# A change to a kernel

A Trainium2 kernel in raw Bass. Each change is traced through the code before it is run; then its result is given, and at the end why.

## The inputs

From the reference program:

~~~python
D_MODEL = 1024
BATCH = 1
SEQ = 1024
DEPTH = 2
GRID_W = 64
CTX_LEN = 256
HEAD_DIM = 64
ROPE_THETA = 10000.0
ROPE_PAIRS_PER_AXIS = HEAD_DIM // 4
QBLOCK = 128
WINDOW = 128
A_HEADS = 8
A_KV_HEADS = 2
B_HEADS = 4
B_V_DIM = 2 * HEAD_DIM
C_HEADS = 8
C_KV_HEADS = 2
N_BRANCHES = 3
A_WIDTH = A_HEADS * HEAD_DIM
B_WIDTH = B_HEADS * B_V_DIM
C_WIDTH = C_HEADS * HEAD_DIM
Q_SIZES = (A_HEADS * HEAD_DIM, B_HEADS * 2 * HEAD_DIM, C_HEADS * HEAD_DIM, N_BRANCHES * D_MODEL)
KV_SIZES = (A_KV_HEADS * HEAD_DIM, A_KV_HEADS * HEAD_DIM, B_HEADS * 2 * HEAD_DIM, B_HEADS * B_V_DIM,
            C_KV_HEADS * HEAD_DIM, C_KV_HEADS * HEAD_DIM)
Q_COLS = sum(Q_SIZES)
IN_COLS = Q_COLS + sum(KV_SIZES)
N_GROUPS = 4
EXPERTS_PER_GROUP = 8
N_EXPERTS = N_GROUPS * EXPERTS_PER_GROUP
TOP_K = 2
EXPERT_HIDDEN = D_MODEL // 2
N_MOD = 6
EPS = 1e-6
NEG_INF = -1e30
kernel_name = "hybrid_diffusion_backbone_ctx_prefix"
~~~

The reference program's inputs, by name, type and shape:

~~~text
x: float32 [1, 1024, 1024]
c: float32 [1, 1024]
ctx: float32 [1, 256, 1024]
c_ctx: float32 [1024]
w_ada: float32 [2, 1024, 6144]
b_ada: float32 [2, 6144]
w_in: float32 [2, 1024, 6144]
a_qnorm: float32 [2, 64]
a_knorm: float32 [2, 64]
b_qnorm: float32 [2, 64]
b_knorm: float32 [2, 64]
c_qnorm: float32 [2, 64]
c_knorm: float32 [2, 64]
lambda_q1: float32 [2, 64]
lambda_k1: float32 [2, 64]
lambda_q2: float32 [2, 64]
lambda_k2: float32 [2, 64]
b_subln: float32 [2, 128]
c_sink: float32 [2, 8]
w_branch_a: float32 [2, 512, 1024]
w_branch_b: float32 [2, 512, 1024]
w_branch_c: float32 [2, 512, 1024]
w_out: float32 [2, 1024, 1024]
w_router_group: float32 [2, 1024, 4]
w_router_expert: float32 [2, 1024, 32]
w_exp_gate: float32 [2, 32, 1024, 512]
w_exp_up: float32 [2, 32, 1024, 512]
w_exp_down: float32 [2, 32, 512, 1024]
~~~

## The kernel

This version passes the check below. Parts that the changes do not touch are left out, as marked.

~~~python
from collections import namedtuple
from contextlib import ExitStack
import math
import numpy as np
import concourse.bass as bass
from concourse import mybir
P = 128
F32 = mybir.dt.float32
F32R = mybir.dt.float32r
BF16 = mybir.dt.bfloat16
I32 = mybir.dt.int32
U32 = mybir.dt.uint32
ALU = mybir.AluOpType
ACT = mybir.ActivationFunctionType
AX = mybir.AxisListType
ds = bass.ds
DEPTH, D, SEQ, CTX = 2, 1024, 1024, 256
T = SEQ + CTX
NT, NL = T // P, SEQ // P
KD = D // P
HD = 64
N_MOD = 6
EPS = 1e-6
NEG = -1e30
GRID_W, THETA = 64, 10000.0
A_Q, B_Q, C_Q, GATES = 0, 512, 1024, 1536
A_K, A_V, B_K, B_V, C_K, C_V = 4608, 4736, 4864, 5376, 5888, 6016
HALF = 256
# ... lines 29 to 31 left out
NG, EG, NE, EH = 4, 8, 32, 512
MAX_JOBS = (2 * T // P + NE) // 2 * 2
Y_COLS = 3 * 512
class Event:
    def __init__(self, sem, slots=0, unit=1):
        self.sem, self.slots, self.unit = sem, slots, unit
    def done(self, g):
        return (g + (1 + self.slots)) * self.unit
    def free(self, g):
        return (g + 1) * self.unit
    def credit(self, eng):
        eng.sem_inc(self.sem, self.slots * self.unit)
def later(g, lag):
    return not isinstance(g, int) or g >= lag
def take_waits(eng, taken):
    eng.sem_inc(taken.sem, 1)
class Stage:
# ... lines 49 to 56 left out
    def ps(self, name, shape, ctx=None):
        return (ctx or self.ctx).enter_context(self.nc.psum_tensor(f"{self.name}_{name}", shape, F32))
# ... lines 59 to 64 left out
    def dma(self, name, slots=0):
        return Event(self.sem(name), slots, 16)
# ... lines 67 to 77 left out
def stage_modulation(nc, io, scr):
    GROUPS, STRIPS, RING = DEPTH * N_MOD * D // 2048, 4, 12
    with Stage(nc, "modulation") as st:
# ... lines 81 to 85 left out
        acc = [st.ps(f"mod_acc{b}", [P, 512]) for b in range(2)]
# ... lines 87 to 91 left out
        add = st.event("mod_bias_added")
# ... lines 93 to 155 left out
def stage_project(nc, io, scr, l, nq):
    with Stage(nc, f"project{l}") as st:
        ident = st.sb("ident", [P, P])
        hT = st.sb("hT", [P, 2, KD, T], F32R)
        with ExitStack() as inner:
            project_heads(nc, io, scr, l, nq, st, inner, ident, hT)
def project_heads(nc, io, scr, l, nq, st, inner, ident, hT):
# ... lines 163 to 165 left out
    w_split = [sb(f"w_split{b}", [P, 2, KD, HALF], F32R) for b in range(2)]
    table = sb("rope_table", [P, 6, NL + 1, 2, HD])
    rope = sb("rope", [P, NL + 1, 2, HD])
    gain = sb("gains", [P, 6, HD])
    square = [sb(f"square{b}", [P, HALF]) for b in range(2)]
# ... lines 171 to 177 left out
    stat = sb("head_stat", [P, 2, 4, 4])
# ... lines 179 to 184 left out
    const_in, rows_in = st.dma("ident_loaded"), st.dma("mod_rows_loaded")
# ... lines 186 to 189 left out
    acc = [st.ps(f"proj_acc{b}", [P, 512], inner) for b in range(4)]
    turn = [st.ps(f"turn_acc{b}", [P, 512], inner) for b in range(2)]
# ... lines 192 to 194 left out
    mm, sq, ss, ms, rt, rs = (st.event("projected"), st.event("head_squares"), st.event("head_sums"),
# ... lines 196 to 199 left out
    tr, ev, v_ev = st.event("head_transposed"), st.event("head_staged"), st.event("values_staged")
# ... lines 201 to 239 left out
    with nc.Block() as block:
# ... lines 241 to 310 left out
        def _(act):
# ... lines 312 to 329 left out
            def norm(t):
                b = t % 2
                act.wait_ge(x_in[t % RING].sem, x_in[t % RING].done(t // RING))
                act.activation(x_square[:, :], xh[t % RING][:, :], ACT.Square,
                               accum_out=n_stat[:, b, 0:1]).then_inc(nsq.sem, 1)
                act.wait_ge(nms.sem, nms.done(t))
                act.activation(n_stat[:, b, 2:3], n_stat[:, b, 1:2], ACT.Sqrt).then_inc(nrt.sem, 1)
# ... lines 337 to 382 left out
        def _(dve):
# ... lines 384 to 394 left out
            def norm(t):
                b, x = t % 2, xh[t % RING]
                if t == 0 or t == NL:
                    dve.wait_ge(rows_in.sem, rows_in.done(2 * (t // NL) + 1))
                    dve.tensor_scalar(rows[:, 1, :], rows[:, 1, :], 1.0, None, ALU.add).then_inc(plus1.sem, 1)
                    dve.wait_ge(plus1.sem, plus1.done(t // NL))
                dve.wait_ge(nsq.sem, nsq.done(t))
                dve.tensor_scalar(n_stat[:, b, 1:2], n_stat[:, b, 0:1], 1.0 / D, EPS, ALU.mult, ALU.add
                                  ).then_inc(nms.sem, 1)
                dve.wait_ge(nrt.sem, nrt.done(t))
                dve.reciprocal(n_stat[:, b, 3:4], n_stat[:, b, 2:3]).then_inc(nrs.sem, 1)
                dve.wait_ge(nrs.sem, nrs.done(t))
                dve.scalar_tensor_tensor(out=x[:, :], in0=x[:, :], scalar=n_stat[:, b, 3:4],
                                         in1=rows[:, 1, :], op0=ALU.mult, op1=ALU.mult).then_inc(nsc.sem, 1)
                dve.wait_ge(nsc.sem, nsc.done(t))
                dve.tensor_tensor(x[:, :], x[:, :], rows[:, 0, :], ALU.add).then_inc(nhd.sem, 1)
            def norm_lo(t):
                dve.wait_ge(nhi.sem, nhi.done(t))
                to = hT[:, :, :, t * P:(t + 1) * P]
# ... lines 414 to 572 left out
def attend_gqa(nc, io, scr, l, nq, st, shared, banded, first=None, before_it=None):
# ... lines 574 to 576 left out
    ident, keys, queries, values, probs, probsT, out, stat, scores, acc = (
# ... lines 578 to 581 left out
    qk, mx, nb, ex, tr, ca, cv, pv, sm, rc, yd = (st.event(f"{tag}_{n}") for n in (
        "scores_done", "row_max", "bias_ready", "exp_done", "probs_transposed", "copied_by_act", "copied_by_dve",
        "values_summed", "denominator", "reciprocal", "out_ready"))
    const_in = shared.const_in
# ... lines 586 to 621 left out
    def loads(sp):
        def load(i, b):
# ... lines 624 to 638 left out
            sp.dma_start(values[b][:, :, :], scr["v"].rearrange("(t p) n -> p t n", p=P)[
                :, :, ds(v_col + (i // 2) * HD, HD)]).then_inc(v_in[b].sem, 16)
        def store(i, b):
            sp.wait_ge(yd.sem, yd.done(i * NS + (b + 1) * nq - 1))
            sp.dma_start(scr["y"][0:nq * P, :].rearrange("(t p) n -> p t n", p=P)[
                :, :, ds(y_col + (i * 2 + b) * HD, HD)], out[b][:, :, :]).then_inc(y_out[b].sem, 16)
        return load, store
    def sync_first(sp):
        load, _ = loads(sp)
        if banded:
            sp.dma_start(band[:, :, :], io["k_band"]).then_inc(band_in.sem, 16)
            sp.dma_start(sink[:, :], io["c_sink"][l].partition_broadcast(P)).then_inc(band_in.sem, 16)
# ... lines 651 to 669 left out
    def tensor(pe):
        def transposes(i, s):
# ... lines 672 to 675 left out
            m.then_inc(tr.sem, 1)
# ... lines 677 to 714 left out
        else:
            pe.wait_ge(const_in.sem, const_in.done(0))
# ... lines 717 to 720 left out
    def scalar(act):
        def copy_out(i, s):
            g, b, n = i * NS + s, s % 2, steps[s].by_act
            act.wait_ge(tr.sem, tr.done(g))
# ... lines 725 to 728 left out
        def body(i):
            for s in range(NS):
# ... lines 731 to 735 left out
                if later(g, 2):
                    act.wait_ge(tr.sem, tr.done(g - 2))
# ... lines 738 to 746 left out
    def vector(dve):
        def copy_out(i, s):
# ... lines 749 to 751 left out
            dve.wait_ge(tr.sem, tr.done(g))
# ... lines 753 to 756 left out
        def finish(i, s):
# ... lines 758 to 764 left out
            dve.reciprocal(stat[:, k, 3:4], stat[:, k, total:total + 1]).then_inc(rc.sem, 1)
# ... lines 766 to 773 left out
        def body(i):
            for s in range(NS):
                g, b, k, sx = i * NS + s, s % 2, s % 4, steps[s]
                dve.wait_ge(qk.sem, qk.done(g))
                dve.tensor_reduce(stat[:, k, 0:1], scores[b][:, sx.cols], AX.X, ALU.max).then_inc(mx.sem, 1)
# ... lines 779 to 792 left out
        if banded:
            dve.wait_ge(band_in.sem, band_in.done(1))
            dve.tensor_copy(ident_r[:, :], ident[:, :]).then_inc(const_split.sem, 1)
            dve.tensor_copy(band_r[:, :, :], band[:, :, :]).then_inc(const_split.sem, 1)
            dve.tensor_scalar(neg_sink[:, :], sink[:, :], -1.0, None, ALU.mult).then_inc(const_split.sem, 1)
# ... lines 798 to 805 left out
def attend_b(nc, io, scr, l, nq, st, shared, before_it):
    NH, VD = 4, 2 * HD
    ident = shared.ident
# ... lines 809 to 813 left out
    p1 = [st.sb(f"p1_{b}", [P, T]) for b in range(2)]
# ... lines 815 to 818 left out
    stat = st.sb("b_stat", [P, 2, 12])
    scores, acc = shared.scores, shared.acc
# ... lines 821 to 827 left out
    lm, cf, df, tr, ca, pv, rc, yd = (
# ... lines 829 to 842 left out
    def loads(sp):
        def load_kv(n, par, prev):
            if prev is not None:
                sp.wait_ge(qk[1].sem, qk[1].done(prev * nq + nq - 1))
            for half in range(2):
                for rep in range(2):
                    for c in range(2):
                        sp.dma_start(keys[rep * HD:(rep + 1) * HD, ds(par, 1), c, half, :].rearrange(
                                         "p o n -> p (o n)").bitcast(F32),
                                     scr["qk"][ds(n * 2 + (SLOT_BK + c), 1), half * HD:(half + 1) * HD, :
                                               ].rearrange("o p n -> (o p) n")).then_inc(k_in.sem, 16)
            if prev is not None:
# ... lines 855 to 858 left out
        def load_q(n, half):
            a, b = (0, nq // 2 * P) if half == 0 else (nq // 2 * P, nq * P)
            if not isinstance(n, int) or n > 0:
# ... lines 862 to 870 left out
    def sync_first(sp):
        load_kv, load_q, _ = loads(sp)
        y_out.credit(sp)
        for j, name in enumerate(("lambda_q1", "lambda_q2", "lambda_k1", "lambda_k2")):
            sp.dma_start(lam_in[:, j, :], io[name][l].partition_broadcast(P)).then_inc(lam_ld.sem, 16)
# ... lines 876 to 892 left out
    def tensor(pe):
        def transposes(n, s):
# ... lines 895 to 897 left out
            if not isinstance(g, int) or g < NH * nq - 1:
# ... lines 899 to 901 left out
            for j in range(sx.n):
                m = pe.transpose(scores[1 - b][:, j * P:(j + 1) * P], p0[b][:, j * P:(j + 1) * P], ident[:, :])
            m.then_inc(tr.sem, 1)
        def sum_values(n, s):
# ... lines 906 to 911 left out
            for j, kt in enumerate(sx.tiles):
                v = values[:, ds(n % 2, 1), kt, :].rearrange("p o n -> p (o n)")
                m = pe.matmul(acc[b][:, 0:VD], probsT[b][:, j, :], v, start=(j == 0), stop=(j == sx.n - 1))
# ... lines 915 to 947 left out
    def scalar(act):
        def copy_out(n, s):
            g, b, w = n * nq + s, s % 2, steps[s].n
            act.wait_ge(tr.sem, tr.done(g))
            if later(g, 2):
                act.wait_ge(pv.sem, pv.done(g - 2))
            act.copy(probsT[b][:, 0:w, :], scores[1 - b][:, 0:w * P].rearrange("p (j n) -> p j n", n=P)
                     ).then_inc(ca.sem, 1)
        def exps(n, s, c, to):
            g, k, sx = n * nq + s, s % 2, steps[s]
            act.wait_ge(nb[c].sem, nb[c].done(g))
            act.activation(to[:, 0:sx.n * P], scores[(s + c) % 2][:, sx.cols], ACT.Exp, scale=SCORE_SCALE,
                           bias=stat[:, k, 2 + c:3 + c], accum_out=stat[:, k, 4 + c:5 + c]
                           ).then_inc(ex[c].sem, 1)
        def body(n):
            for s in range(nq):
                g = n * nq + s
                if later(g, 2):
                    act.wait_ge(tr.sem, tr.done(g - 2))
# ... lines 967 to 970 left out
                exps(n, s, 1, p1[s % 2])
# ... lines 972 to 978 left out
    def vector(dve):
        def row_max(n, s, c):
            g, k, sx = n * nq + s, s % 2, steps[s]
            dve.wait_ge(qk[c].sem, qk[c].done(g))
            dve.tensor_reduce(stat[:, k, c:c + 1], scores[(s + c) % 2][:, sx.cols], AX.X, ALU.max).then_inc(mx[c].sem, 1)
            dve.wait_ge(mx[c].sem, mx[c].done(g))
            dve.tensor_scalar(stat[:, k, 2 + c:3 + c], stat[:, k, c:c + 1], -SCORE_SCALE, None, ALU.mult
                              ).then_inc(nb[c].sem, 1)
        def coefficients(n, s):
# ... lines 988 to 990 left out
            dve.reciprocal(stat[:, k, 6:7], stat[:, k, 5:6]).then_inc(cf.sem, 1)
            if later(g, 2):
                dve.wait_ge(yd.sem, yd.done(g - 2))
            dve.reciprocal(stat[:, k, 8:9], stat[:, k, 4:5]).then_inc(cf.sem, 1)
            dve.wait_ge(cf.sem, cf.done(g * 3))
            dve.tensor_scalar(stat[:, k, 7:8], stat[:, k, 4:5], stat[:, k, 6:7], lam[:, 5:6],
                              ALU.mult, ALU.mult).then_inc(cf.sem, 1)
            w = steps[s].n // 2 * P
            dve.wait_ge(cf.sem, cf.done(g * 3 + 2))
            dve.scalar_tensor_tensor(out=p0[k][:, 0:w], in0=p1[k][:, 0:w], scalar=stat[:, k, 7:8],
                                     in1=p0[k][:, 0:w], op0=ALU.mult, op1=ALU.add).then_inc(dd.sem, 1)
        def finish(n, s):
            g, b = n * nq + s, s % 2
            dve.wait_ge(pv.sem, pv.done(g))
            if s == 0:
                dve.wait_ge(y_out.sem, y_out.free(n))
            dve.tensor_scalar(out[:, ds(n % 2, 1), s, :].rearrange("p o n -> p (o n)"), acc[b][:, 0:VD],
                              stat[:, b, 8:9], None, ALU.mult).then_inc(yd.sem, 1)
# ... lines 1009 to 1019 left out
        dve.tensor_tensor(lam_mul[:, :, :], lam_in[:, 0:2, :], lam_in[:, 2:4, :], ALU.mult).then_inc(lm.sem, 1)
        dve.wait_ge(lm.sem, lm.done(0))
        dve.tensor_reduce(lam[:, 0:2], lam_mul[:, :, :], AX.X, ALU.add).then_inc(lm.sem, 1)
        dve.wait_ge(lm.sem, lm.done(2))
        dve.tensor_tensor(lam[:, 4:5], lam[:, 3:4], lam[:, 2:3], ALU.subtract).then_inc(lm.sem, 1)
        dve.wait_ge(lm.sem, lm.done(3))
        dve.tensor_scalar(lam[:, 5:6], lam[:, 4:5], -lambda_init(l), None, ALU.add).then_inc(lm.sem, 1)
        dve.wait_ge(lm.sem, lm.done(4))
        heads(dve, body)
        coefficients(NH - 1, nq - 1)
        finish(NH - 1, nq - 2)
        finish(NH - 1, nq - 1)
    def gpsimd(pool):
        def body(n):
            for s in range(nq):
# ... lines 1035 to 1041 stand in the diff
                                   ).then_inc(df.sem, 1)
        heads(pool, body)
    return Attention(sync_first, sync, sync_last, tensor, scalar, vector, gpsimd, qk, pv, yd, NH * nq - 1, y_out)
def stage_attend(nc, io, scr, l, nq):
    with Stage(nc, f"attend{l}") as st:
        shared = AttentionBuffers(
            st.dma("constants_loaded"), st.sb("ident", [P, P]), [st.sb(f"keys{b}", [P, 2, T], F32R) for b in range(2)],
            [st.sb(f"queries{b}", [P, T], F32R) for b in range(2)], [st.sb(f"values{b}", [P, NT, HD]) for b in range(2)],
            [st.sb(f"probs{b}", [P, T]) for b in range(2)], [st.sb(f"probsT{b}", [P, NT, P]) for b in range(2)],
            [st.sb(f"out{b}", [P, nq, HD]) for b in range(2)], st.sb("stat", [P, 4, 8]),
            [st.ps(f"scores{b}", [P, 1536]) for b in range(2)], [st.ps(f"out_acc{b}", [P, 512]) for b in range(2)])
        a = attend_gqa(nc, io, scr, l, nq, st, shared, False)
        b = attend_b(nc, io, scr, l, nq, st, shared, a)
        c = attend_gqa(nc, io, scr, l, nq, st, shared, True, first=a, before_it=b)
        with nc.Block() as block:
            @block.sync
            def _(sp):
                sp.dma_start(shared.ident[:, :], io["k_ident"]).then_inc(shared.const_in.sem, 16)
# ... lines 1060 to 1083 left out
def stage_merge(nc, io, scr, l, nq):
    KB = 4
    YK = 3 * KB
    KU = KD + KB
    chunks = [(0, 4), (4, 4)] + ([(8, 2)] if nq > NL else [])
    UC = 3 * KD
    with Stage(nc, f"merge{l}") as st:
        ident = st.sb("ident", [P, P])
        hT = st.sb("hT", [P, 2, KD, 512], F32R)
        yT = st.sb("yT", [P, 2, YK, 512], F32R)
        y = [st.sb(f"y{i}", [P, Y_COLS]) for i in range(4)]
        gain = st.sb("subln_gain", [P, 2 * HD])
        square = st.sb("square", [P, 512])
        stat = st.sb("stat", [P, 4, 4])
        w_raw = [st.sb(f"w_raw{b}", [P, KU, P]) for b in range(3)]
        w_split = [st.sb(f"w_split{b}", [P, 2, KU, P], F32R) for b in range(3)]
        gate = [st.sb(f"gate{b}", [P, 512]) for b in range(3)]
        part = st.sb("part", [P, 512])
# ... lines 1102 to 1108 stand in the diff
            "b_squares", "b_sums", "b_mean_squares", "b_roots", "b_rstd", "b_normed", "b_scaled"))
        g1, tr, yh, yl = (st.event(n) for n in ("gain_scaled", "y_transposed", "yT_hi", "yT_lo"))
        wh, wl, mg, mb, sg, pt, sm, mh, ml = (st.event(n) for n in (
            "w_hi", "w_lo", "gate_products", "branch_products", "gate_ready", "gated_branch", "branch_added",
            "m_hi", "m_lo"))
        i_of, n_tiles = [], 0
# ... lines 1115 to 1120 stand in the diff
                body(c, f)
            body(c, KD - 1)
        def unit(c, f, b):
            return (f + c * KD) * 3 + b
        def ahead(c, f, b, n):
            b += n
            f, b = f + b // 3, b % 3
            if isinstance(f, int) and f >= KD:
                c, f = c + 1, f - KD
            return c, f, b
        with nc.Block() as block:
            @block.sync
            def _(sp):
                def load_w(c, f, b):
                    if c < len(chunks):
                        if later(unit(c, f, b), 3):
                            sp.wait_ge(wl.sem, wl.done(unit(c, f, b) - 3))
# ... lines 1138 to 1168 stand in the diff
            def _(act):
                def split(c, f, b):
                    if c < len(chunks):
                        act.wait_ge(w_in[b].sem, w_in[b].done(f + c * KD))
# ... lines 1173 to 1213 stand in the diff
                def split(c, f, b):
                    if c < len(chunks):
# ... lines 1216 to 1253 stand in the diff
                            if not isinstance(f, int) or f + c * KD > 0:
                                dve.wait_ge(ml.sem, ml.done(f + c * KD - 1))
                            dve.tensor_tensor(m_sum[:, 0:w], gate[b][:, 0:w], acc[:, 3 + b, 0:w], ALU.mult
                                              ).then_inc(pt.sem, 1)
                            continue
                        dve.tensor_tensor(part[:, 0:w], gate[b][:, 0:w], acc[:, 3 + b, 0:w], ALU.mult
                                          ).then_inc(pt.sem, 1)
                        dve.wait_ge(pt.sem, pt.done(u))
                        dve.tensor_tensor(m_sum[:, 0:w], m_sum[:, 0:w], part[:, 0:w], ALU.add).then_inc(sm.sem, 1)
                        dve.wait_ge(sm.sem, sm.done((f + c * KD) * 2 + b - 1))
                    dve.wait_ge(mh.sem, mh.done(f + c * KD))
# ... lines 1265 to 1310 stand in the diff
N_SMALL = C_JOB + MAX_JOBS
def stage_experts(nc, io, scr, l, nq, out):
    with Stage(nc, f"experts{l}") as st:
        logits = st.sb("logits", [P, nq, N_ROUTE])
        row_of = st.sb("row_of", [P, 2, nq], I32)
        weight = st.sb("weight", [P, 2, nq])
        jobs = st.sb("jobs", [1, MAX_JOBS], I32)
        more_pairs = st.sb("more_pairs", [1, 1], I32)
        ident = st.sb("ident", [P, P])
        with ExitStack() as inner:
            output_and_route(nc, io, scr, l, nq, st, inner, ident, logits)
        with ExitStack() as weights:
            raw = [st.sb(f"raw_{n}", [P, 2, 2048], F32, weights) for n in ("gate", "up", "down")]
            raw_in = [[st.dma(f"raw_{n}{half}_loaded") for half in range(2)] for n in ("gate", "up", "down")]
            with ExitStack() as inner:
                deal_rows(nc, io, scr, l, nq, st, inner, logits, row_of, weight, jobs, more_pairs, raw, raw_in)
            with ExitStack() as inner:
                run_experts(nc, io, scr, l, nq, st, inner, ident, jobs, more_pairs, raw, raw_in)
        with ExitStack() as inner:
            combine(nc, io, scr, l, nq, st, inner, row_of, weight, out)
def output_and_route(nc, io, scr, l, nq, st, inner, ident, logits):
# ... lines 1332 to 1342 left out
    hT = [sb(f"hT_tile{b}", [P, KD, P]) for b in range(2)]
    square = sb("square", [P, D])
    stat = sb("norm_stat", [P, 2, 4])
    acc = [st.ps(f"out_acc{b}", [P, D], inner) for b in range(2)]
    acc_t = st.ps("hT_acc", [P, D], inner)
    lg = [st.ps(f"logit_acc{b}", [P, 512], inner) for b in range(2)]
    const_in, rows_in = st.dma("router_loaded"), st.dma("mod_rows_loaded")
    w_in = [st.dma(f"w_loaded{b}") for b in range(RAW)]
    m_in, x_in = ([st.dma(f"{n}{b}") for b in range(2)] for n in ("mT_loaded", "x_loaded"))
    x1_out = [st.dma(f"x1_stored{b}") for b in range(2)]
    h_out = [st.pool_dma(f"h2_stored{b}") for b in range(2)]
    wh, wl, mm, gd, ad = (st.event(n) for n in ("w_hi", "w_lo", "out_products", "out_gated", "x1_ready"))
    sq, ms, rt, rs, plus1, sc, hd, tr, cp, lm, lc = (st.event(n) for n in (
# ... lines 1356 to 1363 left out
    with nc.Block() as block:
        @block.sync
        def _(sp):
# ... lines 1367 to 1379 left out
            for k in range(KD):
                if later(k, RAW):
                    sp.wait_ge(wl.sem, wl.done(k - RAW))
# ... lines 1383 to 1385 left out
            sp.dma_start(ident[:, :], io["k_ident"]).then_inc(const_in.sem, 16)
            sp.dma_start(wr[:, :, :], io["w_router"][l]).then_inc(const_in.sem, 16)
# ... lines 1388 to 1405 left out
        def _(act):
            def copy(t, b):
                act.wait_ge(tr.sem, tr.done(t))
                if later(t, 2):
                    act.wait_ge(lm.sem, lm.done(t - 2))
                act.copy(hT[b][:, :, :], acc_t[:, :].rearrange("p (k n) -> p k n", k=KD)).then_inc(cp.sem, 1)
            def body(p, who):
                for b in range(2):
                    t = p * 2 + b
                    if not isinstance(t, int) or t > 0:
                        copy(t - 1, 1 - b)
                    act.wait_ge(ad.sem, ad.done(t))
                    act.dma_start(scr["x1"][ds(t * P, P), :], o[b][:, :]).then_inc(x1_out[b].sem, 16)
                    act.activation(square[:, :], o[b][:, :], ACT.Square,
                                   accum_out=stat[:, b, 0:1]).then_inc(sq.sem, 1)
                    act.wait_ge(ms.sem, ms.done(t))
                    act.activation(stat[:, b, 2:3], stat[:, b, 1:2], ACT.Sqrt).then_inc(rt.sem, 1)
            for k in range(KD):
                act.wait_ge(w_in[k % RAW].sem, w_in[k % RAW].done(k // RAW))
                act.copy(w[:, 0, k, :], w_raw[k % RAW][:, :]).then_inc(wh.sem, 1)
            pairs(act, body)
            copy(nq - 1, 1)
# ... lines 1428 to 1430 left out
        def _(dve):
# ... lines 1432 to 1435 left out
            def body(p, who):
                for b in range(2):
# ... lines 1438 to 1441 left out
                    dve.tensor_tensor(o[b][:, :], acc[b][:, :], gate[:, who, :], ALU.mult).then_inc(gd.sem, 1)
                    dve.wait_ge(gd.sem, gd.done(t))
                    dve.wait_ge(x_in[b].sem, x_in[b].done(p))
                    dve.tensor_tensor(o[b][:, :], o[b][:, :], x[b][:, :], ALU.add).then_inc(ad.sem, 1)
                    dve.wait_ge(sq.sem, sq.done(t))
                    dve.tensor_scalar(stat[:, b, 1:2], stat[:, b, 0:1], 1.0 / D, EPS, ALU.mult, ALU.add
                                      ).then_inc(ms.sem, 1)
                    dve.wait_ge(rt.sem, rt.done(t))
                    dve.reciprocal(stat[:, b, 3:4], stat[:, b, 2:3]).then_inc(rs.sem, 1)
                    dve.wait_ge(rs.sem, rs.done(t))
                    if later(t, 2):
                        dve.wait_ge(tr.sem, tr.done(t - 2))
                    if later(p, 1):
                        dve.wait_ge(h_out[b].sem, h_out[b].done(p - 1))
                    dve.scalar_tensor_tensor(out=h[b][:, :], in0=o[b][:, :], scalar=stat[:, b, 3:4],
                                             in1=scale[:, who, :], op0=ALU.mult, op1=ALU.mult).then_inc(sc.sem, 1)
                    dve.wait_ge(sc.sem, sc.done(t))
                    dve.tensor_tensor(h[b][:, :], h[b][:, :], shift[:, who, :], ALU.add).then_inc(hd.sem, 1)
                    if later(t, 2):
                        take(t - 2, b)
            for k in range(KD):
                dve.wait_ge(wh.sem, wh.done(k))
                dve.tensor_tensor(w[:, 1, k, :], w_raw[k % RAW][:, :], w[:, 0, k, :].bitcast(F32), ALU.subtract
                                  ).then_inc(wl.sem, 1)
            dve.wait_ge(rows_in.sem, rows_in.done(2))
            dve.tensor_scalar(scale[:, :, :], scale[:, :, :], 1.0, None, ALU.add).then_inc(plus1.sem, 1)
# ... lines 1468 to 1472 left out
        def _(pe):
            PASSES = ((0, 0), (0, 1), (1, 0))
            def first_output():
                pe.wait_ge(m_in[0].sem, m_in[0].done(1))
                for k in range(KD):
                    pe.wait_ge(wl.sem, wl.done(k))
                    for hf in range(D // 512):
                        for i, (a, c) in enumerate(PASSES):
                            m = pe.matmul(acc[0][:, hf * 512:(hf + 1) * 512], mT[0][:, a, k, :],
# ... lines 1482 to 1484 left out
            def output(p, b):
# ... lines 1486 to 1489 left out
                for hf in range(D // 512):
                    for i, (a, c) in enumerate(PASSES):
                        for k in range(KD):
                            m = pe.matmul(acc[b][:, hf * 512:(hf + 1) * 512], mT[b][:, a, k, :],
# ... lines 1494 to 1496 left out
            def transposes(t, b):
# ... lines 1498 to 1502 left out
                m.then_inc(tr.sem, 1)
# ... lines 1504 to 1510 left out
            def body(p, who):
                for b in range(2):
# ... lines 1513 to 1517 left out
                    if isinstance(t, int) and t == 1:
                        pe.wait_ge(const_in.sem, const_in.done(1))
# ... lines 1520 to 1532 left out
def deal_rows(nc, io, scr, l, nq, st, inner, logits, row_of, weight, jobs, more_pairs, raw, raw_in):
# ... lines 1534 to 1554 left out
    acc = st.ps("rank_acc", [P, nq + 1, NE], inner)
# ... lines 1556 to 1678 left out
def run_experts(nc, io, scr, l, nq, st, inner, ident, jobs, more_pairs, raw, raw_in):
    def sb(name, shape, dt=F32):
        return st.sb(name, shape, dt, inner)
    HK = EH // P
    GATE, UP, DOWN = range(3)
    PASSES = ((0, 0), (1, 0), (0, 1))
    lo, hi = NE // 2, MAX_JOBS // 2
# ... lines 1686 to 1691 left out
    hT = sb("hiddenT", [P, 2, HK, P], F32R)
# ... lines 1693 to 1720 left out
    with nc.Block() as block:
# ... lines 1722 to 1740 left out
        def _(pool):
# ... lines 1742 to 1754 left out
            def body(i, last):
                for b in range(2):
# ... lines 1757 to 1761 left out
                    pool.tensor_tensor(w[DOWN][:, 1, 1, :], raw[DOWN][:, 1, :], w[DOWN][:, 0, 1, :].bitcast(F32),
                                       ALU.subtract).then_inc(w_lo_pool.sem, 1)
# ... lines 1764 to 1900 left out
def combine(nc, io, scr, l, nq, st, inner, row_of, weight, out):
    SLOTS = 4
# ... lines 1903 to 1907 left out
    y_in = [[st.pool_dma(f"y{c}_gathered{b}") for b in range(SLOTS)] for c in range(2)]
# ... lines 1909 to 1978 left out
def laid_out(inputs):
    cols = [np.asarray(inputs["c"]).reshape(KD, P).T, np.asarray(inputs["c_ctx"]).reshape(KD, P).T]
    w = np.asarray(inputs["w_in"])
    order = [w[:, :, a:a + n] for a, n in ((A_Q, 512), (B_Q, 512), (C_Q, 512), (B_K, 512), (A_K, P), (C_K, P),
# ... lines 1983 to 1991 left out
def build(nc, io, out, upto=99):
    scr = {n: nc.dram_tensor(n, list(s), dt).ap() for n, s, dt in (
        ("mod", (DEPTH, 2, N_MOD * D), F32),
        ("hT", (2, P, KD, T), F32),
        ("qk", (QK_SLOTS, P, T), F32),
        ("v", (T, V_COLS), F32),
        ("y", (T, Y_COLS), F32),
# ... lines 1999 to 2026 left out
    arrays, io = {}, {}
# ... lines 2028 to 2030 left out
        io[name] = nc.dram_tensor(f"in_{name}_dram", a.shape, mybir.dt.from_np(a.dtype), kind="ExternalInput").ap()
# ... lines 2032 to 2035 left out
~~~

## The check

Each version is built for the chip and then run in the instruction-level simulator with its race detector on. The run must end, and the outputs must be finite and agree with the reference within bounds. A version can fail by a data race, a semaphore race, a deadlock, NaN or inf, wrong values, a read of memory that it has not written, or a refusal by the build. The simulator fills memory that was never written with NaN and refuses most reads of bytes that still belong to an earlier tile.

## Change 1, to the kernel above

~~~diff
--- before.py
+++ after.py
@@ -1035,7 +1035,7 @@
                 g, k, a, w = n * nq + s, s % 2, steps[s].n // 2 * P, steps[s].n * P
                 pool.wait_ge(cf.sem, cf.done(g * 3 + 2))
                 take_waits(pool, taken)
-                pool.tensor_scalar(p1[k][:, a:w], p1[k][:, a:w], stat[:, k, 7:8], None, ALU.mult
+                pool.tensor_tensor(p1[k][:, a:w], p1[k][:, a:w], stat[:, k, 7:8].to_broadcast([P, w - a]), ALU.mult
                                    ).then_inc(p1_scaled.sem, 1)
                 pool.wait_ge(p1_scaled.sem, p1_scaled.done(g))
                 pool.tensor_tensor(p0[k][:, a:w], p0[k][:, a:w], p1[k][:, a:w], ALU.add
@@ -1102,7 +1102,10 @@
         m_sum = st.sb("m_sum", [P, 512])
         m_split = st.sb("m_split", [P, 2, 512], F32R)
         acc = st.ps("acc", [P, 6, 512])
-        const_in, h_in, m_out = st.dma("constants_loaded"), st.dma("hT_loaded"), st.dma("mT_stored")
+        turn = [st.ps(f"turn_acc{b}", [P, 512]) for b in range(2)]
+        const_in, m_out = st.dma("constants_loaded"), st.dma("mT_stored")
+        h_in = [st.dma(f"hT_{n}_loaded") for n in ("hi", "lo")]
+        gain_in = st.dma("gain_loaded")
         y_in = [st.dma(f"y_loaded{i}") for i in range(4)]
         w_in = [st.dma(f"w_loaded{b}") for b in range(3)]
         sq, ss, ms, rt, rs, nr, gn = (st.event(n) for n in (
@@ -1115,6 +1118,10 @@
         for _, n in chunks:
             i_of.append(n_tiles)
             n_tiles += n
+        def pieces(c):
+            n = chunks[c][1]
+            order = [(i, j) for i in range(n) for j in (0, 2)] + [(i, 1) for i in range(n)]
+            return [(i_of[c] * 3 + q, i, j) for q, (i, j) in enumerate(order)]
         def units(eng, c, body):
             body(c, 0)
             with eng.Fori(1, KD - 1) as f:
@@ -1138,31 +1145,41 @@
                         sp.dma_start(w_raw[b][:, :, :].rearrange("p k n -> p (k n)"),
                                      io["w_merge"][l][ds(f, 1), b, :, :, :].rearrange("o p k n -> p (o k n)")
                                      ).then_inc(w_in[b].sem, 16)
-                def load_tokens(c):
+                def load_y(c, i):
+                    t = chunks[c][0] + i
+                    sp.dma_start(y[i][:, :], scr["y"][t * P:(t + 1) * P, :]).then_inc(y_in[i].sem, 16)
+                def load_hT(c, half):
                     t0, n = chunks[c]
-                    for i in range(n):
-                        if c > 0:
-                            sp.wait_ge(tr.sem, tr.done(i_of[c - 1] + i))
-                        sp.dma_start(y[i][:, :], scr["y"][(t0 + i) * P:(t0 + i + 1) * P, :]).then_inc(y_in[i].sem, 16)
-                    if c > 0:
-                        sp.wait_ge(mg.sem, mg.done(unit(c, 0, 0) - 1))
-                    for half in range(2):
-                        sp.dma_start(hT[:, half, :, 0:n * P].bitcast(F32),
-                                     scr["hT"][half, :, :, t0 * P:(t0 + n) * P]).then_inc(h_in.sem, 16)
+                    sp.dma_start(hT[:, half, :, 0:n * P].bitcast(F32), scr["hT"][half, :, :, t0 * P:(t0 + n) * P]
+                                 ).then_inc(h_in[half].sem, 16)
                 def body(c, f):
                     t0, n = chunks[c]
                     for b in range(3):
                         load_w(*ahead(c, f, b, 3))
+                    if isinstance(f, int) and f == KD - 1 and c + 1 < len(chunks):
+                        sp.wait_ge(mg.sem, mg.done(unit(c, f, 2)))
+                        for half in range(2):
+                            load_hT(c + 1, half)
                     sp.wait_ge(ml.sem, ml.done(f + c * KD))
                     sp.dma_start(scr["mT"].rearrange("c p k n -> p c k n")[:, :, ds(f, 1), t0 * P:(t0 + n) * P
                                                                               ].rearrange("p c o n -> p c (o n)"),
                                  m_split[:, :, 0:n * P].bitcast(F32)).then_inc(m_out.sem, 16)
+                    if isinstance(f, int) and f == 0 and c + 1 < len(chunks):
+                        sp.wait_ge(tr.sem, tr.done(pieces(c)[-1][0]))
+                        for i in range(chunks[c + 1][1]):
+                            load_y(c + 1, i)
                 sp.dma_start(ident[:, :], io["k_ident"]).then_inc(const_in.sem, 16)
-                sp.dma_start(gain[:, :], io["b_subln"][l].partition_broadcast(P)).then_inc(const_in.sem, 16)
-                for b in range(3):
-                    load_w(0, 0, b)
+                load_y(0, 0)
+                load_w(0, 0, 0)
+                load_hT(0, 0)
+                load_y(0, 1)
+                load_w(0, 0, 1)
+                sp.dma_start(gain[:, :], io["b_subln"][l].partition_broadcast(P)).then_inc(gain_in.sem, 16)
+                load_y(0, 2)
+                load_hT(0, 1)
+                load_y(0, 3)
+                load_w(0, 0, 2)
                 for c in range(len(chunks)):
-                    load_tokens(c)
                     units(sp, c, body)
                 sp.wait_ge(m_out.sem, m_out.done(len(chunks) * KD - 1))
             @block.scalar
@@ -1173,41 +1190,46 @@
                         if later(unit(c, f, b), 3):
                             act.wait_ge(mb.sem, mb.done(unit(c, f, b) - 3))
                         act.copy(w_split[b][:, 0, :, :], w_raw[b][:, :, :]).then_inc(wh.sem, 1)
-                def prepare(c):
-                    for i in range(chunks[c][1]):
-                        n = i_of[c] + i
-                        act.wait_ge(y_in[i].sem, y_in[i].done(c))
-                        if later(n, 1):
-                            act.wait_ge(ss.sem, ss.done(n - 1))
-                        act.activation(square[:, :], y[i][:, 512:1024], ACT.Square).then_inc(sq.sem, 1)
-                        act.wait_ge(ms.sem, ms.done(n))
-                        act.activation(stat[:, 2, :], stat[:, 1, :], ACT.Sqrt).then_inc(rt.sem, 1)
-                        if i:
-                            copy_hi(c, i - 1)
-                    copy_hi(c, chunks[c][1] - 1)
-                def copy_hi(c, i):
+                def norm(c, i):
                     n = i_of[c] + i
-                    act.wait_ge(tr.sem, tr.done(n))
-                    act.copy(yT[:, 0, :, i * P:(i + 1) * P],
-                             acc[:, (n % 2) * 3:(n % 2) * 3 + 3, :].rearrange("p b (j n) -> p (b j) n", n=P)
-                             ).then_inc(yh.sem, 1)
+                    act.wait_ge(y_in[i].sem, y_in[i].done(c))
+                    if later(n, 1):
+                        act.wait_ge(ss.sem, ss.done(n - 1))
+                    act.activation(square[:, :], y[i][:, 512:1024], ACT.Square).then_inc(sq.sem, 1)
+                    act.wait_ge(ms.sem, ms.done(n))
+                    act.activation(stat[:, 2, :], stat[:, 1, :], ACT.Sqrt).then_inc(rt.sem, 1)
+                def round_y(c, number, i, j):
+                    act.wait_ge(tr.sem, tr.done(number))
+                    if c:
+                        act.wait_ge(mb.sem, mb.done(unit(c, 0, 0) - 1))
+                    act.copy(yT[:, 0, j * KB:(j + 1) * KB, i * P:(i + 1) * P],
+                             turn[number % 2][:, :].rearrange("p (j n) -> p j n", n=P)).then_inc(yh.sem, 1)
                 def body(c, f):
                     w = chunks[c][1] * P
                     for b in range(3):
                         u = unit(c, f, b)
+                        if isinstance(f, int) and f == 0 and b < 2:
+                            for piece in pieces(c)[4 * (c == 0) if b == 0 else 6:6 if b == 0 else None]:
+                                round_y(c, *piece)
                         split(*ahead(c, f, b, 2))
                         act.wait_ge(mg.sem, mg.done(u))
                         if later(u, 3):
                             act.wait_ge(pt.sem, pt.done(u - 3))
                         act.activation(gate[b][:, 0:w], acc[:, b, 0:w], ACT.Sigmoid).then_inc(sg.sem, 1)
+                        if isinstance(f, int) and f == KD - 1 and b < 2 and c + 1 < len(chunks):
+                            for i in range(chunks[c + 1][1] // 2):
+                                norm(c + 1, b * (chunks[c + 1][1] // 2) + i)
                     act.wait_ge(sm.sem, sm.done((f + c * KD) * 2 + 1))
                     if not isinstance(f, int) or f + c * KD > 0:
                         act.wait_ge(m_out.sem, m_out.done(f + c * KD - 1))
                     act.copy(m_split[:, 0, 0:w], m_sum[:, 0:w]).then_inc(mh.sem, 1)
                 split(0, 0, 0)
+                for piece in pieces(0)[0:4]:
+                    round_y(0, *piece)
                 split(0, 0, 1)
+                for i in range(chunks[0][1]):
+                    norm(0, i)
                 for c in range(len(chunks)):
-                    prepare(c)
                     units(act, c, body)
             @block.vector
             def _(dve):
@@ -1216,38 +1238,42 @@
                         dve.wait_ge(wh.sem, wh.done(unit(c, f, b)))
                         dve.tensor_tensor(w_split[b][:, 1, :, :], w_raw[b][:, :, :],
                                           w_split[b][:, 0, :, :].bitcast(F32), ALU.subtract).then_inc(wl.sem, 1)
-                def prepare(c):
-                    for i in range(chunks[c][1]):
-                        n = i_of[c] + i
-                        dve.wait_ge(sq.sem, sq.done(n))
-                        dve.tensor_reduce(stat[:, 0, :], square[:, :].rearrange("p (h d) -> p h d", h=4), AX.X,
-                                          ALU.add).then_inc(ss.sem, 1)
-                        dve.wait_ge(ss.sem, ss.done(n))
-                        dve.tensor_scalar(stat[:, 1, :], stat[:, 0, :], 1.0 / (2 * HD), EPS, ALU.mult, ALU.add
-                                          ).then_inc(ms.sem, 1)
-                        dve.wait_ge(rt.sem, rt.done(n))
-                        dve.reciprocal(stat[:, 3, :], stat[:, 2, :]).then_inc(rs.sem, 1)
-                        dve.wait_ge(rs.sem, rs.done(n))
-                        yb = y[i][:, 512:1024].rearrange("p (h d) -> p h d", h=4)
-                        dve.tensor_tensor(yb, yb, stat[:, 3, :].unsqueeze(2).to_broadcast([P, 4, 2 * HD]), ALU.mult
-                                          ).then_inc(nr.sem, 1)
-                        dve.wait_ge(nr.sem, nr.done(n))
-                        dve.tensor_tensor(yb, yb, gain[:, :].unsqueeze(1).to_broadcast([P, 4, 2 * HD]), ALU.mult
-                                          ).then_inc(gn.sem, 1)
-                        if i:
-                            copy_lo(c, i - 1)
-                    copy_lo(c, chunks[c][1] - 1)
-                def copy_lo(c, i):
+                def norm(c, i):
                     n = i_of[c] + i
-                    dve.wait_ge(yh.sem, yh.done(n))
-                    dve.tensor_tensor(yT[:, 1, :, i * P:(i + 1) * P],
-                                      acc[:, (n % 2) * 3:(n % 2) * 3 + 3, :].rearrange("p b (j n) -> p (b j) n", n=P),
-                                      yT[:, 0, :, i * P:(i + 1) * P].bitcast(F32), ALU.subtract).then_inc(yl.sem, 1)
+                    dve.wait_ge(sq.sem, sq.done(n))
+                    dve.tensor_reduce(stat[:, 0, :], square[:, :].rearrange("p (h d) -> p h d", h=4), AX.X,
+                                      ALU.add).then_inc(ss.sem, 1)
+                    dve.wait_ge(ss.sem, ss.done(n))
+                    dve.tensor_scalar(stat[:, 1, :], stat[:, 0, :], 1.0 / (2 * HD), EPS, ALU.mult, ALU.add
+                                      ).then_inc(ms.sem, 1)
+                    dve.wait_ge(rt.sem, rt.done(n))
+                    dve.reciprocal(stat[:, 3, :], stat[:, 2, :]).then_inc(rs.sem, 1)
+                    dve.wait_ge(rs.sem, rs.done(n))
+                    yb = y[i][:, 512:1024].rearrange("p (h d) -> p h d", h=4)
+                    dve.tensor_tensor(yb, yb, stat[:, 3, :].unsqueeze(2).to_broadcast([P, 4, 2 * HD]), ALU.mult
+                                      ).then_inc(nr.sem, 1)
+                    dve.wait_ge(nr.sem, nr.done(n))
+                    dve.tensor_tensor(yb, yb, gain[:, :].unsqueeze(1).to_broadcast([P, 4, 2 * HD]), ALU.mult
+                                      ).then_inc(gn.sem, 1)
+                def rest_of_y(c, number, i, j):
+                    dve.wait_ge(yh.sem, yh.done(number))
+                    to = yT[:, :, j * KB:(j + 1) * KB, i * P:(i + 1) * P]
+                    dve.tensor_tensor(to[:, 1], turn[number % 2][:, :].rearrange("p (j n) -> p j n", n=P),
+                                      to[:, 0].bitcast(F32), ALU.subtract).then_inc(yl.sem, 1)
                 def body(c, f):
                     w = chunks[c][1] * P
                     for b in range(3):
                         u = unit(c, f, b)
+                        if isinstance(f, int) and f == 0 and b == 0:
+                            for piece in pieces(c)[4 * (c == 0):6]:
+                                rest_of_y(c, *piece)
                         split(*ahead(c, f, b, 2))
+                        if isinstance(f, int) and f == 0 and b == 0:
+                            for piece in pieces(c)[6:]:
+                                rest_of_y(c, *piece)
+                        if isinstance(f, int) and f == KD - 1 and 0 < b and c + 1 < len(chunks):
+                            for i in range(chunks[c + 1][1] // 2):
+                                norm(c + 1, (b - 1) * (chunks[c + 1][1] // 2) + i)
                         dve.wait_ge(sg.sem, sg.done(u))
                         dve.wait_ge(mb.sem, mb.done(u))
                         if b == 0:
@@ -1265,46 +1291,75 @@
                     dve.tensor_tensor(m_split[:, 1, 0:w], m_sum[:, 0:w], m_split[:, 0, 0:w].bitcast(F32),
                                       ALU.subtract).then_inc(ml.sem, 1)
                 split(0, 0, 0)
+                for piece in pieces(0)[0:4]:
+                    rest_of_y(0, *piece)
                 split(0, 0, 1)
-                dve.wait_ge(const_in.sem, const_in.done(1))
+                dve.wait_ge(gain_in.sem, gain_in.done(0))
                 dve.tensor_scalar(gain[:, :], gain[:, :], 1.0 - lambda_init(l), None, ALU.mult).then_inc(g1.sem, 1)
                 dve.wait_ge(g1.sem, g1.done(0))
+                for i in range(chunks[0][1]):
+                    norm(0, i)
                 for c in range(len(chunks)):
-                    prepare(c)
                     units(dve, c, body)
             @block.tensor
             def _(pe):
+                PASSES = ((0, 0), (1, 0), (0, 1))
+                def gate_pass(c, f, b, i):
+                    w, (a, x) = chunks[c][1] * P, PASSES[i]
+                    for k in range(KD):
+                        m = pe.matmul(acc[:, b, 0:w], w_split[b][:, a, k, :], hT[:, x, k, 0:w],
+                                      start=(i == 0 and k == 0), stop=(i == 2 and k == KD - 1))
+                    if i == 2:
+                        m.then_inc(mg.sem, 1)
+                def branch(c, f, b):
+                    w = chunks[c][1] * P
+                    for i, (a, x) in enumerate(PASSES):
+                        for k in range(KB):
+                            m = pe.matmul(acc[:, 3 + b, 0:w], w_split[b][:, a, KD + k, :], yT[:, x, b * KB + k, 0:w],
+                                          start=(i == 0 and k == 0), stop=(i == 2 and k == KB - 1))
+                    m.then_inc(mb.sem, 1)
+                def turn_y(c, number, i, j):
+                    if j == 1:
+                        pe.wait_ge(gn.sem, gn.done(i_of[c] + i))
+                    else:
+                        pe.wait_ge(y_in[i].sem, y_in[i].done(c))
+                    if number >= 2:
+                        pe.wait_ge(yl.sem, yl.done(number - 2))
+                    for k in range(KB):
+                        m = pe.transpose(turn[number % 2][:, k * P:(k + 1) * P],
+                                         y[i][:, (j * KB + k) * P:(j * KB + k + 1) * P], ident[:, :])
+                    m.then_inc(tr.sem, 1)
+                def free(c, f, b):
+                    u = unit(c, f, b)
+                    pe.wait_ge(wl.sem, wl.done(u))
+                    if later(u, 3):
+                        pe.wait_ge(pt.sem, pt.done(u - 3))
+                def first_body(c):
+                    todo = pieces(c)
+                    for b in range(3):
+                        for i in range(3):
+                            for piece in todo[:2]:
+                                turn_y(c, *piece)
+                            todo = todo[2:]
+                            if i == 0:
+                                free(c, 0, b)
+                            if b == 0 and i in (0, 2):
+                                pe.wait_ge(h_in[i // 2].sem, h_in[i // 2].done(c))
+                            gate_pass(c, 0, b, i)
+                    pe.wait_ge(yl.sem, yl.done(pieces(c)[-1][0]))
+                    for b in range(3):
+                        branch(c, 0, b)
                 def body(c, f):
-                    w = chunks[c][1] * P
+                    if isinstance(f, int) and f == 0:
+                        first_body(c)
+                        return
                     for b in range(3):
-                        u = unit(c, f, b)
-                        pe.wait_ge(wl.sem, wl.done(u))
-                        if later(u, 3):
-                            pe.wait_ge(pt.sem, pt.done(u - 3))
-                        for bank, act_T, k0, n in ((b, hT, 0, KD), (3 + b, yT, KD, KB)):
-                            for i, (a, x) in enumerate(((0, 0), (0, 1), (1, 0))):
-                                for k in range(n):
-                                    kk = k if act_T is hT else b * KB + k
-                                    m = pe.matmul(acc[:, bank, 0:w], w_split[b][:, a, k0 + k, :],
-                                                  act_T[:, x, kk, 0:w], start=(i == 0 and k == 0),
-                                                  stop=(i == 2 and k == n - 1))
-                            m.then_inc(mg.sem if act_T is hT else mb.sem, 1)
-                pe.wait_ge(const_in.sem, const_in.done(1))
+                        free(c, f, b)
+                        for i in range(3):
+                            gate_pass(c, f, b, i)
+                        branch(c, f, b)
+                pe.wait_ge(const_in.sem, const_in.done(0))
                 for c in range(len(chunks)):
-                    for i in range(chunks[c][1]):
-                        n = i_of[c] + i
-                        pe.wait_ge(gn.sem, gn.done(n))
-                        if c and i < 2:
-                            pe.wait_ge(pt.sem, pt.done(unit(c, 0, 0) - 1))
-                        if i >= 2:
-                            pe.wait_ge(yl.sem, yl.done(n - 2))
-                        for j in range(YK):
-                            bank = (n % 2) * 3 + j // 4
-                            m = pe.transpose(acc[:, bank, (j % 4) * P:(j % 4 + 1) * P], y[i][:, j * P:(j + 1) * P],
-                                             ident[:, :])
-                        m.then_inc(tr.sem, 1)
-                    pe.wait_ge(h_in.sem, h_in.done(c * 2 + 1))
-                    pe.wait_ge(yl.sem, yl.done(i_of[c] + chunks[c][1] - 1))
                     units(pe, c, body)
 N_ROUTE = NG + NE
 C_PICK4, C_PICK32, C_TILE, C_JOB = 0, 4, 36, 46
~~~

### Trace

1. The diff, in order.
 - `attend_b`, Pool: `tensor_scalar` on `p1[k][:, a:w]` becomes `tensor_tensor` with `stat[:, k, 7:8].to_broadcast(...)`.
 - `stage_merge` declarations: PSUM `turn` (2 x [P,512] F32), `h_in` split into two semaphores, new `gain_in`.
 - `pieces(c)`: numbers the (tile i, branch j) transposes.
 - SP: `load_tokens` is replaced by `load_y` and `load_hT`. The next chunk's y is loaded at f = 0 and its hT at f = 7.
 - ACT: `prepare` and `copy_hi` become `norm` and `round_y`, placed inside `body`.
 - DVE: `prepare` and `copy_lo` become `norm` and `rest_of_y`, placed inside `body`.
 - PE: matmuls are split into `gate_pass`, `branch`, `turn_y`, `free` and `first_body`.

2. Pool hunk. Does the broadcast operand fit, and is it written in time? `stat[:, k, 7:8]` is [P,1] F32 in SBUF, stretched to w-a columns to match `p1`. Its writer is the DVE `tensor_scalar` carrying the third `cf` increment of g. Pool waits `cf.done(g * 3 + 2)`, which covers it. The bytes read and the wait are those of the old instruction, and Pool may run a two-input op from SBUF. This closes.

3. PSUM. `acc` [P,6,512] F32 takes 6 banks and `turn` takes 2. The total is 8 of 8 banks, so it fits. A matmul still writes at most 512 fp32, one bank. Gate sums in bank b interleave with transposes, but those go to `turn` banks, so no open group has its bits cleared.

4. `pieces(0)`, n = 4: numbers 0..7 are (0,0),(0,2),(1,0),(1,2),(2,0),(2,2),(3,0),(3,2), and 8..11 are (0..3,1). `pieces(1)` runs 12..23. `pieces(2)`, n = 2, runs 24..29. `first_body` takes two per pass, so six passes consume 12.

5. PE, chunk 0. The order is turns 0,1; `wl.done(0)`; `h_in[0]`; pass 0; turns 2,3; pass 1; turns 4,5; `h_in[1]`; pass 2, giving mg = 1. Passes 0 and 1 use x = 0 and pass 2 uses x = 1, so each half of hT is waited for before its use. Turn n waits `yl.done(n - 2)`, so a `turn` bank is rewritten only after DVE has read it, and DVE's read follows ACT's through `yh`. No bank conflict is left there.

6. Can chunk 0 start without a cycle? ACT: split 0, rounds 0..3, split 1, norms 0..3, rounds 4,5, split 2, `mg.done(0)`, sigmoid, rounds 6..11, split 3. DVE: split 0, rests 0..3, split 1, gain, norms 0..3, rests 4,5, split 2, rests 6..11, then sg and mb. Turn 8 needs `gn.done(0)`, which the norms already supply. Split 3 on ACT needs `mb.done(0)`. PE reaches that after `yl.done(11)`, which needs only rounds and rests already issued ahead. Chunk 0's first body completes.

7. Is y normalised in place while being transposed? DVE `norm` writes columns 512:1024. Pieces with j = 0 and j = 2 read 0:512 and 1024:1536, and j = 1 waits `gn`. The ranges are disjoint, so this closes.

8. Reloads. `load_y(1, i)` follows `tr.done(11)`, after every read of y in chunk 0 and after the `y_in` waits of PE and ACT have passed. `load_hT(1, half)` follows `mg.done(unit(0, 7, 2))` = mg 24, the last gate read. Both are ordered.

9. Middle trip, f = 3, u = 9..11. ACT splits u+2 before its sigmoid of u, and DVE splits u+2 before its `sg` wait of u. PE `free(u)` waits `wl.done(u)` and `pt.done(u - 3)`. No norm runs here, and the trip advances.

10. Last trip of chunk 0, f = 7, u = 21, 22, 23: do the two norm placements agree? ACT at b = 0 does `split(*ahead(0, 7, 0, 2))`, which is (0,7,2), unit 23, bringing wh to 24. It then waits `mg.done(21)`, runs the sigmoid (sg = 22), and since `b < 2` calls `norm(1, 0)`, n = 4. That norm waits `y_in[0].done(1)`, met by the load at f = 0, and `ss.done(3)`, met. It issues Square (sq = 5) and then executes `act.wait_ge(ms.sem, ms.done(n))`, needing ms = 5.

11. Who raises ms to 5? Only DVE's `norm(1, 0)`. In DVE's body the guard is `0 < b`, so it runs at b = 1, with call `(b - 1) * 2 + i` = 0. The DVE order at b = 1 is `split(*ahead(c, f, b, 2))` first, `norm` after it.

12. What does that DVE split wait on? `ahead(0, 7, 1, 2)`: b becomes 3, so f = 8, b = 0. f >= KD = 8 gives c = 1, f = 0, so the unit is 24. `c < len(chunks)` holds, since there are at least two chunks. DVE then executes `dve.wait_ge(wh.sem, wh.done(unit(c, f, b)))`, needing wh = 25.

13. Who raises wh to 25? Only ACT's split of unit 24, called in ACT's b = 1, program-later than the norm of step 10. ACT has issued splits 0 and 1 before the loop and one per unit after, so through u = 21 that makes 24. ACT therefore waits for ms = 5 with wh = 24, while DVE waits for wh = 25 with ms = 4.

14. Can anything loosen the cycle? `Event.done` with slots 0 is g + 1, so no credit is present. The Trainium skill's PSUM page ("Engine vs sequencer instructions") gives the ScalarE and VectorE queues as strict FIFO, so neither engine can pull its later instruction forward. DVE does finish b = 0 (sg = 22 and mb = 22 arrive), so it truly arrives at the wh wait. PE finishes unit 23's matmuls at most and then also needs wl of unit 24. The cycle depends on no timing.

15. Remaining places. Had it run on, chunk 2 with n = 2 would call norms 0 and 1, and `yT` writes by ACT wait `mb.done(unit(c, 0, 0) - 1)`. `gain_in` is waited for before gain is scaled. No other fault shows in these.

16. Weighing. Everything before f = 7 of chunk 0 is ordered, so no race or bad value should come first. The ACT norm after unit 21 and the DVE split before its norm wait on each other on every schedule, in the first layer's merge stage. The forecast is a deadlock there.

Verdict before the run: it deadlocks (chance of passing: 3 in 100).

### Result

The version deadlocked.

~~~text
DeadlockException: Deadlock detected!
simulate(): machine quiescent with 17 timeline(s) still parked — deadlock:
  core 0 I-13502: parked on SemWait { wait: SyncWait { sync_type: semaphore, id: 112, ant_name: Some("merge0_m_lo"), wait_mode: sem_ge_imm, wait_value: Some(8), wait_reg: None }, receive_overhead_ns: 0 }
  core 0 I-13757: parked on SemWait { wait: SyncWait { sync_type: semaphore, id: 245, ant_name: Some("merge0_b_mean_squares"), wait_mode: sem_ge_imm, wait_value: Some(5), wait_reg: None }, receive_overhead_ns: 8 }
  core 0 I-14210: parked on SemWait { wait: SyncWait { sync_type: semaphore, id: 254, ant_name: Some("merge0_w_hi"), wait_mode: sem_ge_imm, wait_value: Some(25), wait_reg: None }, receive_overhead_ns: 7 }
[cut]
~~~

## Trying a fix

Steps 10 to 13 found this fault: the printed parks are ACT on `merge0_b_mean_squares` at 5 and DVE on `merge0_w_hi` at 25. A repair must run DVE's `norm` before its `split`; at `b == 2` the same order would block unit 25. The message is cut.

~~~diff
--- before.py
+++ after.py
@@ -1268,11 +1268,11 @@
                             for piece in pieces(c)[4 * (c == 0):6]:
                                 rest_of_y(c, *piece)
+                        if isinstance(f, int) and f == KD - 1 and 0 < b and c + 1 < len(chunks):
+                            for i in range(chunks[c + 1][1] // 2):
+                                norm(c + 1, (b - 1) * (chunks[c + 1][1] // 2) + i)
                         split(*ahead(c, f, b, 2))
                         if isinstance(f, int) and f == 0 and b == 0:
                             for piece in pieces(c)[6:]:
                                 rest_of_y(c, *piece)
-                        if isinstance(f, int) and f == KD - 1 and 0 < b and c + 1 < len(chunks):
-                            for i in range(chunks[c + 1][1] // 2):
-                                norm(c + 1, (b - 1) * (chunks[c + 1][1] // 2) + i)
                         dve.wait_ge(sg.sem, sg.done(u))
                         dve.wait_ge(mb.sem, mb.done(u))
~~~

DVE now answers each ACT norm, issued after the sigmoid of unit u - 1, before it waits for the split that ACT issues next. This holds at `b` 1 and 2 and for both chunk sizes. No count or buffer changes. PE needs only splits already done for units 22 and 23. In the next `first_body`, turns, rounds and rests then advance in matching order. The remaining risk is a race in chunk 1 or 2 that the deadlock hid, which looks small. Chance of passing: 90 in 100.

The patched version passed the check.

The patch cures the cycle: the check passed with both layers' merge stages run to the end. The patched version was not run on a chip. DVE's splits of the next chunk's first two units now come behind the norms. The try's "must" is too strong: ACT's norms could instead have moved below its splits at `b` 1 and 2. The Pool hunk and the new `turn` banks passed only together with the rest, so neither is proven alone.

## Why change 1 failed

Two in-order engines that hand work to each other must issue the handoffs in compatible order. The waits are semaphore counts in the code, and the Trainium skill's PSUM page gives the ScalarE and VectorE queues as strict FIFO, so a chip would hang as well. Before the change, `prepare(c)` ran outside `units` on both engines, so the norms of a chunk fell between the same two splits in ACT's order and in DVE's.

The trace in hindsight. The forecast was right, and steps 10 to 13 decided it. One clause of step 14 is inexact: PE does not stop at unit 23's matmuls, because `first_body(1)` issues the transposes of pieces 12 and 13 before `free(1, 0, 0)`. Their waits, `y_in[0].done(1)`, `yl.done(10)` and `yl.done(11)`, are already met. PE then needs `wl` of unit 24, as step 14 says, so the cycle is not affected. The failing run shows that chunk 0 advances to f = 7, since SP's wait on `merge0_m_lo` for 8 is that trip's. It did not reach the merge of chunks 1 and 2, which step 15 treats only briefly; the patched version ran them and met no complaint from the check.

To carry over. When work that hands off between two in-order engines is moved into a loop that also prefetches between them, write each engine's order of the two handoffs for the trip concerned, and check that the two do not each wait for a signal that the other issues only after its own wait.
